# A change to a kernel

A Trainium2 kernel in Tile. Each change is traced through the code before it is run; then its result is given, and at the end why.

## The inputs

From the reference program:

~~~python
D_MODEL = 1024
BATCH = 1
SEQ = 1024
DEPTH = 2
DEC_BATCH = 8
DEC_SEQ = 4
PAST_LEN = 1024
PAGE_SIZE = 128
R_HEADS = 8
R_HEAD_DIM = 64
R_WIDTH = R_HEADS * R_HEAD_DIM
DECAY_LORA = 64
ICLR_LORA = 64
GATE_LORA = 128
SHIFT_W = 3 * R_WIDTH + DECAY_LORA + ICLR_LORA + GATE_LORA
A_HEADS = 8
KV_HEADS = 2
HEAD_DIM = 64
Q_WIDTH = A_HEADS * HEAD_DIM
KV_WIDTH = KV_HEADS * HEAD_DIM
GROUP = A_HEADS // KV_HEADS
WINDOW = 128
BLOCK = 128
ROPE_THETA = 10000.0
ATTN_SCALE = HEAD_DIM ** -0.5
IN_W = SHIFT_W + Q_WIDTH + 2 * KV_WIDTH + 2 * D_MODEL
D_FF = 4 * D_MODEL
ALPHA = (2 * DEPTH) ** 0.25
BETA = (8 * DEPTH) ** -0.25
LN_EPS = 1e-5
GN_EPS = 64e-5
kernel_name = 'rwkv7_swa_sink_gated_hybrid_step'
_drawn_inputs = setup_inputs
def setup_inputs(seed: int = 0) -> dict:
    key = jax.random.key(seed)
    ks = iter(jax.random.split(key, 32))
    f32 = jnp.float32
    nrm = lambda shape, s: jax.random.normal(next(ks), shape, f32) * s
    L = DEPTH
    wbuf = min(WINDOW, PAST_LEN)
    return {
        'x_prompt': nrm((BATCH, SEQ, D_MODEL), 1.0),
        'x_sample': nrm((DEC_BATCH, DEC_SEQ, D_MODEL), 1.0),
        'state_wkv': nrm((L, DEC_BATCH, R_HEADS, R_HEAD_DIM, R_HEAD_DIM), 0.5),
        'state_shift': nrm((L, DEC_BATCH, SHIFT_W), 1.0),
        'cache_k_win': nrm((L, DEC_BATCH, wbuf, KV_HEADS, HEAD_DIM), 1.0),
        'cache_v_win': nrm((L, DEC_BATCH, wbuf, KV_HEADS, HEAD_DIM), 1.0),
        'w_in': nrm((L, D_MODEL, IN_W), D_MODEL ** -0.5),
        'mu_shift': jax.random.uniform(next(ks), (L, SHIFT_W), f32),
        'decay_base': jax.random.uniform(next(ks), (L, R_WIDTH), f32, -6.0, -1.0),
        'decay_up': nrm((L, DECAY_LORA, R_WIDTH), 0.5 * DECAY_LORA ** -0.5),
        'iclr_base': nrm((L, R_WIDTH), 0.1),
        'iclr_up': nrm((L, ICLR_LORA, R_WIDTH), 0.5 * ICLR_LORA ** -0.5),
        'gate_up': nrm((L, GATE_LORA, R_WIDTH), GATE_LORA ** -0.5),
        'k_k': 0.85 + nrm((L, R_WIDTH), 0.05),
        'k_a': 1.0 + nrm((L, R_WIDTH), 0.05),
        'r_k': nrm((L, R_HEADS, R_HEAD_DIM), 0.1),
        'lnx_g': 1.0 + nrm((L, R_WIDTH), 0.05),
        'lnx_b': nrm((L, R_WIDTH), 0.02),
        'sinks': nrm((L, A_HEADS), 0.5),
        'w_br_rwkv': nrm((L, R_WIDTH, D_MODEL), BETA * R_WIDTH ** -0.5),
        'w_br_attn': nrm((L, Q_WIDTH, D_MODEL), BETA * Q_WIDTH ** -0.5),
        'w_out': nrm((L, D_MODEL, D_MODEL), BETA * D_MODEL ** -0.5),
        'ln1_g': 1.0 + nrm((L, D_MODEL), 0.05),
        'ln1_b': nrm((L, D_MODEL), 0.02),
        'w_ff_up': nrm((L, D_MODEL, D_FF), D_MODEL ** -0.5),
        'w_ff_down': nrm((L, D_FF, D_MODEL), BETA * D_FF ** -0.5),
        'ln2_g': 1.0 + nrm((L, D_MODEL), 0.05),
        'ln2_b': nrm((L, D_MODEL), 0.02),
    }
def setup_inputs(seed=0):
    import zlib
    import numpy as np
    out = dict(_drawn_inputs(seed))
    spreads = {}
    factors = {'r_k': 3.251, 'lnx_g': 8.0, 'lnx_b': 34.963, 'sinks': 189.93, 'w_br_attn': 2.927}
    for name, (base, spread) in spreads.items():
        noise = np.random.default_rng([zlib.crc32(name.encode()), seed]).standard_normal(out[name].shape)
        drawn = base * np.exp(spread * noise) if base else spread * noise
        out[name] = __import__('jax').numpy.asarray(drawn.astype(out[name].dtype))
    for name, factor in factors.items():
        out[name] = (out[name] * factor).astype(out[name].dtype)
    return out
~~~

## The kernel

This version passes the check below. Parts that the changes do not touch are left out, as marked.

~~~python
import math
from collections import deque
from contextlib import ExitStack
import numpy as np
import concourse.bass as bass
import concourse.tile as tile
from concourse import mybir
F32 = mybir.dt.float32
F32R = mybir.dt.float32r
I32 = mybir.dt.int32
AF = mybir.ActivationFunctionType
ALU = mybir.AluOpType
AX = mybir.AxisListType
L = 2
DM = 1024
TP = 1024
NB, NS = 8, 4
T = TP + NB * NS
KD = DM // 128
CH = [(0, 384), (384, 384), (768, 288)]
# ... lines 21 to 27 left out
Z_WA, Z_GD = 0, 1
Z_K, Z_R, Z_V = 2, 6, 10
Z_Q, Z_AK, Z_AV = 14, 18, 19
Z_GR, Z_GA = 20, 28
P_MU, P_KK, P_KA, P_RK, P_IB = 0, 14, 18, 22, 26
P_L1G, P_L1B, P_L2G, P_L2B = 30, 38, 46, 54
P_SINK, P_SINKS, P_DB, P_N = 62, 70, 71, 75
class Slots:
    def __init__(self, pool, name, n, nm):
        self.pool, self.name, self.nm = pool, name, nm
        self.free = [deque(range(n)) for _ in CH]
    def get(self, c, dtype=F32):
        j = self.free[c].popleft()
        tag = f"{self.name}{c}_{j}"
        t = self.pool.tile([128, CH[c][1]], dtype, tag=tag, name=self.nm(tag))
        return Slot(t, self, c, j)
class Slot:
# ... lines 45 to 49 left out
    def put(self):
        self.pool.free[self.c].append(self.j)
class Step:
    def __init__(self, l, pr, ci):
        self.l, self.pr, self.ci = l, pr, ci
        self.c0, self.n = CH[ci]
        self.np_ = min(self.n, TP - self.c0)
        self.nb = self.np_ // 128
        self.smp = self.np_ < self.n
class Kern:
    def __init__(self, tc, i, o, ctx):
        self.tc, self.nc, self.i, self.o = tc, tc.nc, i, o
        nc = tc.nc
# ... lines 63 to 69 stand in the diff
        self.pv = pool("psv", 1, space=bass.MemoryType.PSUM)
        self.pc = pool("psc", 3, space=bass.MemoryType.PSUM)
        self.dr = pool("dram", 1, space=bass.MemoryType.DRAM)
        self.n = 0
        def const(name, shape):
            t = self.cp.tile(list(shape), F32, tag=name, name=name)
            nc.sync.dma_start(out=t, in_=i[name])
            return t
        self.ident = const("ident", (128, 128))
        self.ones = const("ones", (128, 128))
        self.hsel = const("hsel", (128, 32))
# ... lines 81 to 94 stand in the diff
        return f"{s}_{self.n}"
    def ps(self, pool, tag):
        return pool.tile([128, 512], F32, tag=tag, name=self.nm(tag))
    def wload(self, src):
        nc = self.nc
        raw = self.rp.tile([128, 1024], F32, tag="raw", name=self.nm("raw"))
        nc.sync.dma_start(out=raw, in_=src)
        w = self.wp.tile([128, 2, 8, 128], F32R, tag="w", name=self.nm("w"))
        wf = w.rearrange("p a k c -> p a (k c)")
        nc.scalar.copy(wf[:, 0, :], raw)
        nc.vector.tensor_tensor(wf[:, 1, :], raw, wf[:, 0, :].bitcast(F32), op=ALU.subtract)
        return w
    def gemm(self, w, k0, rhs, n):
        nc = self.nc
        p = self.ps(self.mm, "mm")
        nk = len(rhs)
        for k in range(nk):
            hi, lo = rhs[k]
            wh, wl = w[:, 0, k0 + k, :], w[:, 1, k0 + k, :]
            for j, (a, b) in enumerate(((wh, hi), (wh, lo), (wl, hi))):
                nc.tensor.matmul(p[:, :n], lhsT=a, rhs=b[:, :n], start=(k == 0 and j == 0),
                                 stop=(k == nk - 1 and j == 2))
        return p
    def split(self, src, hi, lo):
        self.nc.scalar.copy(hi, src)
        self.nc.vector.tensor_tensor(lo, src, hi.bitcast(F32), op=ALU.subtract)
    def xr(self, c):
        return [(self.x[k][c][0].t, self.x[k][c][1].t) for k in range(KD)]
    def newton(self, pool, v, shape):
        nc = self.nc
        y = pool.tile(list(shape), F32, tag="nwy", name=self.nm("nwy"))
        u = pool.tile(list(shape), F32, tag="nwu", name=self.nm("nwu"))
        nc.vector.tensor_scalar(y.bitcast(I32), v.bitcast(I32), -0.5, MAGIC, op0=ALU.mult, op1=ALU.add)
        for _ in range(3):
            nc.vector.tensor_tensor(u, y, y, op=ALU.mult)
            nc.vector.scalar_tensor_tensor(u, u, -0.5, v, op0=ALU.mult, op1=ALU.mult)
            nc.vector.scalar_tensor_tensor(y, u, 1.5, y, op0=ALU.add, op1=ALU.mult)
        return y
    def layer_norm(self, tmp, small, acc, c, gcol, bcol, out=None):
        nc, par = self.nc, self.par
        c0, n = CH[c]
# ... lines 136 to 153 left out
        pv = self.ps(self.pg, "g")
# ... lines 155 to 168 left out
        pr = self.ps(self.pg, "g")
        for bi, (b, m) in enumerate(blks):
            nc.tensor.matmul(pr[:, b:b + m], lhsT=rb[0:m, bi, :], rhs=self.ident[0:m, 0:m], start=True, stop=True)
        for k in range(KD):
# ... lines 173 to 175 left out
            if out is None:
                hi, lo = self.outer.get(c, F32R), self.outer.get(c, F32R)
# ... lines 178 to 185 left out
    def attention(self, l):
        nc, tc, i, o = self.nc, self.tc, self.i, self.o
        with ExitStack() as ctx:
            ap = ctx.enter_context(tc.tile_pool(name=f"att{l}", bufs=1))
            ap2 = ctx.enter_context(tc.tile_pool(name=f"att2{l}", bufs=2))
# ... lines 191 to 206 left out
            def rope(zt, dst, scale):
                w = self.wload(i["w_in"][l, zt])
                raw = ap2.tile([128, T], F32, tag="qraw", name=self.nm("qraw"))
# ... lines 210 to 301 left out
            for g in range(2):
                sc = self.ps(self.pg, "g")
# ... lines 304 to 308 left out
                nc.tensor.matmul(sc[:, 128:160], lhsT=qs[:, 4 * g:4 * g + 4].rearrange("p e a c d -> p (e a c d)"),
                                 rhs=kf[:, TP:T], start=True, stop=True)
                p = softmax([sc[:, 0:160]], amask_s[:, g, :], self.par[:, P_SINKS:P_SINKS + 1], 160, 1)
                pt = self.ps(self.pg, "g")
                nc.tensor.transpose(pt[:, 0:128], p[:, 0, 0:128], self.ident)
                nc.tensor.transpose(pt[0:32, 128:256], p[:, 0, 128:160], self.ident)
                pT = ap3.tile([128, 512], F32, tag="pT", name=self.nm("pT"))
                nc.scalar.copy(pT[:, 0:128], pt[:, 0:128])
                nc.scalar.copy(pT[0:32, 128:256], pt[0:32, 128:256])
                for kv in range(2):
                    r = slice(64 * kv, 64 * kv + 64)
# ... lines 320 to 323 left out
                        b = 4 * g + b4
                        nc.tensor.matmul(po[r, b * 16:b * 16 + 16], lhsT=vc[:, b, r],
                                         rhs=pT[:, 32 * b4 + 16 * kv:32 * b4 + 16 * kv + 16],
                                         start=False, stop=(b4 == 3))
            ys = ap.tile([128, 4, 32], F32, tag="ys", name=self.nm("ys"))
# ... lines 329 to 334 stand in the diff
        for ci, (c0, n) in enumerate(CH):
            p = self.gemm(w, 0, self.xr(ci), n)
# ... lines 337 to 342 stand in the diff
            self.b1 = b1 = ctx.enter_context(tc.tile_pool(name=f"rw{l}", bufs=1))
            self.b2 = b2 = ctx.enter_context(tc.tile_pool(name=f"rw2{l}", bufs=2))
            self.b3 = ctx.enter_context(tc.tile_pool(name=f"rw3{l}", bufs=3))
            self.rd = ctx.enter_context(tc.tile_pool(name=f"rwd{l}", bufs=2, space=bass.MemoryType.DRAM))
# ... lines 347 to 404 stand in the diff
                    self.step_inv(steps[j + 1])
                if st.smp:
                    self.step_sample(st)
                self.step_post(st)
                if j + 2 < 12:
                    prep(j + 2)
                if st.ci == 2:
# ... lines 412 to 419 stand in the diff
        nc = self.nc
        c0, n = CH[ci]
        np_ = min(n, TP - c0)
        mu = self.par[:, P_MU + zt:P_MU + zt + 1]
        cz, shout = self.cz, self.shout
        nc.scalar.activation(out=out[:, :n], in_=p[:, :n], func=AF.Copy, scale=self.omu[:, zt:zt + 1])
        prev = self.zero1 if ci == 0 else cz[:, zt, ci - 1:ci]
        nc.vector.scalar_tensor_tensor(out[:, 1:np_], p[:, 0:np_ - 1], mu, out[:, 1:np_], op0=ALU.mult, op1=ALU.add)
        nc.vector.scalar_tensor_tensor(out[:, 0:1], prev, mu, out[:, 0:1], op0=ALU.mult, op1=ALU.add)
        last = cz[:, zt, ci:ci + 1] if ci < 2 else shout[:, zt, 0:1]
        nc.scalar.copy(last, p[:, np_ - 1:np_])
        if np_ < n:
            bt = lambda a: a[:, np_:n].rearrange("p (b t) -> p b t", b=8)
            nc.vector.scalar_tensor_tensor(bt(out)[:, :, 1:4], bt(p)[:, :, 0:3], mu, bt(out)[:, :, 1:4],
                                           op0=ALU.mult, op1=ALU.add)
            nc.vector.scalar_tensor_tensor(bt(out)[:, :, 0], self.ssh[:, zt, :], mu, bt(out)[:, :, 0],
                                           op0=ALU.mult, op1=ALU.add)
            nc.scalar.copy(shout[:, zt, 1:9], bt(p)[:, :, 3])
    def step_prep(self, st):
# ... lines 439 to 448 stand in the diff
        pl = t1("sg")
        nc.scalar.activation(out=pl[:, :n], in_=pw[:, :n], func=AF.Sigmoid, bias=pcol(P_DB))
        nc.vector.tensor_tensor_scan(pl[:, :np_], self.smask[:, :np_], pl[:, :np_], 0.0, op0=ALU.mult, op1=ALU.add)
        if smp:
            nc.vector.tensor_tensor_scan(pl[:, np_:n], self.smask[:, 384:416], pl[:, np_:n], 0.0,
                                         op0=ALU.mult, op1=ALU.add)
        pa = g()
        nc.tensor.matmul(pa[:, :n], lhsT=self.lup[64:128, fcol], rhs=self.la[64:128, c0:c0 + n], start=True, stop=True)
        a = t1("a")
        nc.scalar.activation(out=a[:, :n], in_=pa[:, :n], func=AF.Sigmoid, bias=pcol(P_IB))
        nch = np_ // 64
        eL = t1("eL", (128, 390), b3)
        st.eLp = eLp = eL[:, :nch * 65].rearrange("p (c t) -> p c t", t=65)
# ... lines 462 to 468 left out
                                 func=AF.Exp, scale=-C_DECAY)
        enL = t1("enL")
        nc.scalar.activation(out=enL[:, :n], in_=pl[:, :n], func=AF.Exp, scale=C_DECAY)
        rkk = st.rkk = t1("rkk", (128, 3, 256), b3)
        bk = t1("bk", (128, 3, 256))
# ... lines 474 to 482 stand in the diff
        nc.scalar.activation(out=sq[:, :n], in_=zk[:, :n], func=AF.Square, scale=pcol(P_KK))
        pn = g()
        for b in range(3):
            nc.tensor.matmul(pn[:, b * 32:b * 32 + 32], lhsT=sq[:, b * 128:b * 128 + 128], rhs=self.hsel,
# ... lines 487 to 489 left out
        rs = self.newton(b1, v.rearrange("p a b -> p (a b)"), (128, 6))
        rb = t1("sq")
        nc.vector.tensor_copy(rb.rearrange("p (b c) -> p b c", c=64), rs.unsqueeze(2).to_broadcast([128, 6, 64]))
        pb = g()
        for b in range(nb):
# ... lines 495 to 499 left out
        nc.vector.scalar_tensor_tensor(kk[:, :n], zk[:, :n], pcol(P_KK), pb[:, :n], op0=ALU.mult, op1=ALU.mult)
        mid = lambda t: t[:, 0:nb, 64:192].rearrange("p b (e c) -> p b e c", e=2)
        outer = lambda t: t[:, 0:nb, :].rearrange("p b (f c) -> p b f c", f=4)[:, :, 0:4:3, :]
        ch = lambda t: t[:, :np_].rearrange("p (b e c) -> p b e c", b=nb, e=2)
# ... lines 504 to 510 left out
        nc.scalar.activation(out=a[:, :n], in_=a[:, :n], func=AF.Identity, scale=pcol(P_KA), bias=self.oka[:, pr:pr + 1])
        km = a
        nc.vector.tensor_tensor(km[:, :n], zk[:, :n], a[:, :n], op=ALU.mult)
        nc.vector.tensor_tensor(mid(bk), ch(bb), ch(enL), op=ALU.mult)
        nc.vector.tensor_tensor(outer(bk), ch(km), ch(enL), op=ALU.mult)
# ... lines 516 to 524 stand in the diff
        pd = t1("sq")
        if smp:
            nc.gpsimd.memset(pd[:, n:384], 0.0)
        nc.vector.scalar_tensor_tensor(pd[:, :n], zr[:, :n], pcol(P_RK), km[:, :n], op0=ALU.mult, op1=ALU.mult)
        pn = g()
        for b in range(3):
            nc.tensor.matmul(pn[:, b * 32:b * 32 + 32], lhsT=pd[:, b * 128:b * 128 + 128], rhs=self.hsel,
                             start=True, stop=True)
# ... lines 533 to 539 stand in the diff
                pa = g()
# ... lines 541 to 551 stand in the diff
        vt = st.vt = t1("vt", (128, 3, 128), b3)
        nc.scalar.copy(vt[:, 0:nb, :].rearrange("p b c -> p (b c)"), pt[:, :np_])
        if smp:
            nc.gpsimd.memset(vt[:, 2, :], 0.0)
            pt = g()
            nc.tensor.transpose(pt[0:32, 0:128], zv[:, np_:n], self.ident)
            nc.scalar.copy(vt[0:32, 2, :], pt[0:32, 0:128])
        bkt = st.bkt = t1("bkt", (128, 3, 256), b2)
        for b in range(nb):
            pt = g()
            for e in range(2):
# ... lines 563 to 631 stand in the diff
        yt = st.yt = t1("yt", (128, 3, 128), b2)
        if st.smp:
            nc.gpsimd.memset(yt[:, 2, :], 0.0)
        cc = lambda: self.ps(self.pc, "c")
        hs = lambda h: slice(64 * h, 64 * h + 64)
        for b in range(nb):
            for e in range(2):
                Pb = 64 if e == 0 else 0
                B, K = slice(Pb, Pb + 64), slice(64 - Pb, 128 - Pb)
                S0, S1 = S[e], S[1 - e]
                es = slice(e * 128, e * 128 + 128)
                sav = t1("sav", (128, 128), b3)
                nc.gpsimd.tensor_copy(sav[K, :], vt[K, b, :])
                ecol = eLp[:, 2 * b + e, 64:65]
                sd = t1("sd", (128, 128), b2)
                nc.gpsimd.tensor_scalar(sd, S0, ecol, None, op0=ALU.mult)
# ... lines 648 to 665 stand in the diff
                nc.scalar.copy(yt[K, b, :], stt[K, 0:128])
    def step_post(self, st):
        nc, t1, b1, b2 = self.nc, self.t1, self.b1, self.b2
        yt, vt, lnx, nb, n, np_ = st.yt, st.vt, st.lnx, st.nb, st.n, st.np_
        gg = t1("gg")
        nc.sync.dma_start(out=gg[:, :n], in_=self.d_gg[st.l][st.pr, :, st.c0:st.c0 + n])
# ... lines 672 to 674 left out
        nc.vector.tensor_reduce(out=mu, in_=y6, op=ALU.add, axis=AX.X)
        nc.vector.tensor_scalar(mu, mu, 1.0 / 64, None, op0=ALU.mult)
        b6 = lambda t: t.unsqueeze(2).to_broadcast([128, 6, 64])
# ... lines 678 to 681 left out
        nc.vector.tensor_reduce(out=va, in_=sq.rearrange("p (g c) -> p g c", c=64), op=ALU.add, axis=AX.X)
        nc.vector.tensor_scalar(va, va, 1.0 / 64, GN_EPS, op0=ALU.mult, op1=ALU.add)
        rs = self.newton(b1, va, (128, 6))
        nc.vector.tensor_tensor(y6, y6, b6(rs), op=ALU.mult)
        lb = lambda j: lnx[:, j, :].unsqueeze(1).to_broadcast([128, 3, 128])
        nc.vector.tensor_tensor(yt, yt, lb(0), op=ALU.mult)
        nc.vector.tensor_tensor(yt, yt, lb(1), op=ALU.add)
        bo = t1("gsq")
        nc.gpsimd.tensor_tensor(bo.rearrange("p (g c) -> p g c", c=64), vt.rearrange("p b (h c) -> p (b h) c", h=2),
                                b6(st.rk), op=ALU.mult)
        nc.vector.tensor_tensor(yf, yf, bo, op=ALU.add)
# ... lines 693 to 699 left out
    def step_sample(self, st):
        nc, i, o, t1, b1, b2 = self.nc, self.i, self.o, self.t1, self.b1, self.b2
        l, pr, rkks, bks, vt, yt, eLs = st.l, st.pr, st.rkks, st.bks, st.vt, st.yt, st.eLs
        cc = lambda: self.ps(self.pc, "c")
        vv = lambda: self.ps(self.pv, "v")
        hs = lambda h: slice(64 * h, 64 * h + 64)
        K, B = slice(0, 32), slice(32, 64)
        Ss = t1("Ss", (128, 8, 128))
# ... lines 708 to 711 left out
        for h in range(2):
            pa = cc()
# ... lines 714 to 734 left out
        stt = cc()
# ... lines 736 to 739 left out
        rn = t1("rn", (128, 128), b2)
        nc.vector.tensor_scalar(rn[B, :], stt[B, 0:128], -1.0, None, op0=ALU.mult)
        sa = cc()
        for h in range(2):
            nc.tensor.matmul(sa[B, hs(h)], lhsT=Xs[B, h, :], rhs=rn[B, hs(h)], start=True, stop=True)
        sav = t1("savs", (64, 128))
# ... lines 746 to 756 left out
        for q in range(2):
# ... lines 758 to 763 left out
            pv = pS.rearrange("p (b c) -> p b c", b=4)
# ... lines 765 to 769 left out
    def mix(self, l, inner, small):
        nc, i = self.nc, self.i
        xf = [[inner.get(c) for c in range(3)] for _ in range(KD)]
        for k in range(KD):
            for c in range(3):
                hi, lo = self.x[k][c]
                nc.vector.tensor_tensor(xf[k][c].f, hi.f, lo.f, op=ALU.add)
        def load(src, pool):
            y = [[None] * 3 for _ in range(4)]
            for k in range(4):
                for c, (c0, n) in enumerate(CH):
                    raw, hi, lo = inner.get(c), pool.get(c, F32R), pool.get(c, F32R)
                    nc.sync.dma_start(out=raw.f, in_=src[k, :, c0:c0 + n])
                    self.split(raw.f, hi.t, lo.t)
                    raw.put()
                    y[k][c] = (hi, lo)
            return y
# ... lines 787 to 824 left out
        ws = [self.wload(i["w_out"][l, m]) for m in range(5, 8)]
# ... lines 826 to 832 left out
    def ff(self, l, inner, small):
# ... lines 834 to 836 left out
        def up(w, h, f, c):
            n = CH[c][1]
            p = self.gemm(w, 0, self.xr(c), n)
            z, hi, lo = inner.get(c), inner.get(c, F32R), inner.get(c, F32R)
# ... lines 841 to 844 left out
            h[f, c] = (hi, lo)
        def down(w, h, m, c, gi):
            n = CH[c][1]
            p = self.gemm(w, (m % 2) * 4, [(h[f, c][0].t, h[f, c][1].t) for f in range(G)], n)
            a = acc[m][c].f
            if gi == 0:
                hi, lo = self.x[m][c]
                nc.vector.scalar_tensor_tensor(a, hi.f, ALPHA, p[:, :n], op0=ALU.mult, op1=ALU.add)
                nc.vector.scalar_tensor_tensor(a, lo.f, ALPHA, a, op0=ALU.mult, op1=ALU.add)
            else:
                nc.vector.tensor_tensor(a, a, p[:, :n], op=ALU.add)
        for gi in range(ng):
            h = {}
            if gi == 0:
                ws = [self.wload(i["w_up"][l, f]) for f in range(3)]
                for c in range(3):
                    for f in range(3):
                        up(ws[f], h, f, c)
            for f in range(3 if gi == 0 else 0, G):
                w = self.wload(i["w_up"][l, gi * G + f])
                for c in range(3):
                    up(w, h, f, c)
            last = gi == ng - 1
            if last:
                for r in self.x:
                    for a, b in r:
                        a.put()
                        b.put()
                self.x = [[None] * 3 for _ in range(KD)]
                ws = [self.wload(i["w_down"][l, gi, mp]) for mp in range(4)]
            for mp in range(0 if last else 4):
                w = self.wload(i["w_down"][l, gi, mp])
                for m in (2 * mp, 2 * mp + 1):
                    for c in range(3):
                        down(w, h, m, c, gi)
            for c in range(3):
                if last:
                    for m in range(KD):
                        down(ws[m // 2], h, m, c, gi)
# ... lines 884 to 886 left out
                if last:
                    self.layer_norm(inner, small, [acc[k][c] for k in range(KD)], c, P_L2G, P_L2B,
                                    out=self.o["y"] if l == L - 1 else None)
    def run(self):
        nc, tc, i = self.nc, self.tc, self.i
        self.x = [[None] * 3 for _ in range(KD)]
        for c, (c0, n) in enumerate(CH):
            for k in range(KD):
                raw = self.rp.tile([128, 1024], F32, tag="raw", name=self.nm("raw"))
                nc.sync.dma_start(out=raw[:, :n], in_=i["x"][k, :, c0:c0 + n])
                self.x[k][c] = (self.outer.get(c, F32R), self.outer.get(c, F32R))
                self.split(raw[:, :n], self.x[k][c][0].t, self.x[k][c][1].t)
# ... lines 899 to 906 stand in the diff
                self.ff(l, inner, sp)
def build(tc, i, o):
    with ExitStack() as ctx:
        Kern(tc, i, o, ctx).run()
def constants():
    c = {}
    f = np.float32
    c["ident"] = np.eye(128, dtype=f)
    c["ones"] = np.full((128, 128), 1.0 / DM, f)
    hs = np.zeros((128, 32), f)
    hs[:64, 0] = 1
    hs[64:, 1] = 1
    c["hsel"] = hs
    s = np.concatenate([np.arange(384) % 64, np.arange(32) % 4])
    c["smask"] = np.broadcast_to((s != 0).astype(f), (128, 416))
    s = np.arange(64)
    le, lt = (s[:, None] <= s[None]).astype(f), (s[:, None] < s[None]).astype(f)
    gm = np.zeros((128, 2, 128), f)
    for e in range(2):
        Pb = 64 if e == 0 else 0
        Pk = 64 - Pb
        gm[:, e, Pk:Pk + 64] = np.concatenate([le, le])
        gm[Pk:Pk + 64, e, Pb:Pb + 64] = lt
        gm[Pb:Pb + 64, e, Pb:Pb + 64] = -lt
    c["gmask"] = gm.reshape(128, 256)
    s = np.arange(32)
    same = s[:, None] // 4 == s[None] // 4
# ... lines 934 to 945 stand in the diff
    am = np.full((4, 2, 4, 4, 2, 160), NEG, f)
    for b4 in range(4):
        for t in range(4):
            for g in range(2):
# ... lines 950 to 952 left out
    c["amask_s"] = am.reshape(128, 2, 160)
    pos = np.concatenate([np.arange(TP), np.tile(1024 + np.arange(NS), NB)]).astype(f)
    half = 32
    inv = (np.float64(10000.0) ** (-(np.arange(half).astype(f) / f(half)).astype(np.float64))).astype(f)
    ang = (pos[None, :] * inv[:, None]).astype(f)
    co, si = np.cos(ang.astype(np.float64)).astype(f), np.sin(ang.astype(np.float64)).astype(f)
    c["cos"] = np.tile(co, (4, 1))
    c["sin"] = np.concatenate([-si, si, -si, si], 0)
    return {k: np.ascontiguousarray(v) for k, v in c.items()}
def layout(v):
    v = {k: np.asarray(a) for k, a in v.items()}
    d = constants()
    x = np.concatenate([v["x_prompt"][0], v["x_sample"].reshape(NB * NS, DM)], 0)
    d["x"] = x.T.reshape(KD, 128, T)
    cols = [np.arange(1536, 1792)]
    for base in (512, 0, 1024):
        cols += [np.arange(base, base + 512)]
    qh = lambda h: np.arange(1792 + 64 * h, 1792 + 64 * h + 64)
# ... lines 971 to 974 left out
    tiles = lambda w, m: w.reshape(L, -1, 128, m, 128).transpose(0, 3, 2, 1, 4)
    d["w_in"] = tiles(v["w_in"][:, :, cols], 36).reshape(L, 36, 128, 1024)
# ... lines 977 to 985 left out
    par = np.zeros((L, 128, P_N), np.float32)
# ... lines 987 to 1003 left out
    lnx = np.stack([v["lnx_g"].reshape(L, 4, 128), v["lnx_b"].reshape(L, 4, 128)], 2)
# ... lines 1005 to 1016 left out
def unlayout(r, zc):
    y = r["y"].reshape(DM, T).T
    pw = r["p_wkv"].reshape(L, 1, 8, 64, 64).transpose(0, 1, 2, 4, 3)
# ... lines 1020 to 1026 left out
    return tuple(np.ascontiguousarray(a) for a in outs)
# ... lines 1028 to 1039 left out
~~~

## The check

Each version is built for the chip and then run in the instruction-level simulator with its race detector on. The run must end, and the outputs must be finite and agree with the reference within bounds. A version can fail by a data race, a semaphore race, a deadlock, NaN or inf, wrong values, a read of memory that it has not written, or a refusal by the build. The simulator fills memory that was never written with NaN and refuses most reads of bytes that still belong to an earlier tile. Tile gives a tile its slot at its first write; tiles of one tag take their slots in the order in which the code first writes them, while other ready work may be reordered; a deadlock over slots is found when the kernel is built. The race detector takes semaphore waits and drains, with what follows from them, as order. Queue order serves between TensorE's matmuls and transposes, except in the row-tile case below; on another engine it does not order a compute instruction's write after an earlier compute instruction's read, whatever the distance. It also counts as data races, when nothing orders them, two engines on one PSUM bank and 32-partition quadrant, reads included; two matmuls from different row tiles of one tiling mode into one bank and quadrant; and two Pool instructions in which different Q7 cores both read or both write the same 16 partitions, the cores being counted from each operand's start partition. A wait on an engine's compute instruction covers its earlier compute instructions. Most reads of SBUF or PSUM bytes last written under another tensor's name are refused, padding included.

## Change 1, to the kernel above

~~~diff
--- before.py
+++ after.py
@@ -63,7 +63,7 @@
         pool = lambda name, bufs, **k: ctx.enter_context(tc.tile_pool(name=name, bufs=bufs, **k))
         self.cp = pool("const", 1)
         self.xp = pool("xpool", 1)
-        self.wp = pool("wpool", 4)
+        self.wp = pool("wpool", 3)
         self.rp = pool("rawpool", 2)
         self.mm = pool("psmm", 2, space=bass.MemoryType.PSUM)
         self.pg = pool("psg", 2, space=bass.MemoryType.PSUM)
@@ -81,14 +81,24 @@
         self.smask = const("smask", (128, 416))
         self.gmask = const("gmask", (128, 256))
         self.gmask_s = const("gmask_s", (64, 64))
+        self.xinit = {nb: const(f"xinit{nb}", (32 * nb, 8, 16)) for nb in (2, 3)}
+        self.m16 = const("m16", (128, 32))
         self.bmask2 = const("bmask2", (64, 8))
         self.zero1 = self.cp.tile([128, 1], F32, tag="zero1", name="zero1")
         nc.vector.memset(self.zero1, 0.0)
         self.outer = Slots(self.xp, "x", 2 * KD, self.nm)
+        z = self.rp.tile([128, 1024], F32, tag="raw", name="zz")[:, 0:192]
+        nc.vector.memset(z, 0.0)
+        self.scX = []
+        for k in range(2):
+            t = self.dr.tile([6, 4, 32, 32], F32, tag=f"scX{k}", name=f"scX{k}")
+            nc.sync.dma_start(out=t.rearrange("g h s t -> (h s) g t"), in_=z.rearrange("p (g t) -> p g t", g=6))
+            self.scX.append(t)
         dt = lambda name, shape: self.dr.tile(list(shape), F32, tag=name, name=name)
         self.d_ya = [dt(f"d_ya{l}", (4, 128, T)) for l in range(L)]
         self.d_yr = [dt(f"d_yr{l}", (4, 128, T)) for l in range(L)]
         self.d_gg = [dt(f"d_gg{l}", (4, 128, T)) for l in range(L)]
+        self.d_z = [dt(f"d_z{l}", (14, 128, T)) for l in range(L)]
         self.d_g = [dt(f"d_g{l}", (16, 128, T)) for l in range(L)]
     def nm(self, s):
         self.n += 1
@@ -329,6 +339,8 @@
             nc.vector.tensor_copy(ys.rearrange("p i (b t) -> p i b t", b=8),
                                   po[:, 0:128].rearrange("p (b i t) -> p i b t", b=8, i=4))
             nc.sync.dma_start(out=self.d_ya[l][:, :, TP:T].rearrange("i p t -> p i t"), in_=ys)
+            for z in (Z_WA, Z_K, Z_R, Z_V, Z_GD):
+                self.project(l, z)
     def gate(self, l, m, pool):
         nc = self.nc
         w = self.wload(self.i["w_in"][l, Z_GR + m])
@@ -337,6 +349,29 @@
             s = pool.tile([128, 384], F32, tag="gs", name=self.nm("gs"))
             nc.scalar.activation(out=s[:, :n], in_=p[:, :n], func=AF.Sigmoid)
             nc.sync.dma_start(out=self.d_g[l][m, :, c0:c0 + n], in_=s[:, :n])
+    def layer_consts(self, l, ctx):
+        nc, tc, i, par = self.nc, self.tc, self.i, self.par
+        self.lp = ctx.enter_context(tc.tile_pool(name=f"lay{l}", bufs=1))
+        t1 = lambda *a, **k: self.t1(*a, pool=self.lp, **k)
+        self.ssh = t1("ssh", (128, 14, 8))
+        nc.sync.dma_start(out=self.ssh, in_=i["shift_fm"][l])
+        self.shout = t1("shout", (128, 14, 9))
+        self.cz = t1("cz", (128, 14, 2))
+        self.omu = t1("omu", (128, 14))
+        nc.vector.tensor_scalar(self.omu, par[:, P_MU:P_MU + 14], -1.0, 1.0, op0=ALU.mult, op1=ALU.add)
+        self.la = t1("la", (128, T))
+    def project(self, l, zt):
+        nc = self.nc
+        w = self.wload(self.i["w_in"][l, zt])
+        for ci, (c0, n) in enumerate(CH):
+            p = self.gemm(w, 0, self.xr(ci), n)
+            z = self.t1("z", pool=self.lp, bufs=2)
+            self.shift(p, zt, ci, z)
+            if zt == Z_WA:
+                nc.scalar.activation(out=self.la[0:64, c0:c0 + n], in_=z[0:64, :n], func=AF.Tanh)
+                nc.gpsimd.tensor_copy(self.la[64:128, c0:c0 + n], z[64:128, :n])
+            else:
+                nc.sync.dma_start(out=self.d_z[l][zt, :, c0:c0 + n], in_=z[:, :n])
     def rwkv(self, l):
         nc, tc, i, o, par = self.nc, self.tc, self.i, self.o, self.par
         with ExitStack() as ctx:
@@ -347,58 +382,32 @@
             t1 = self.t1
             self.lup = t1("lup", (128, 512))
             nc.sync.dma_start(out=self.lup, in_=i["lora_up"][l])
-            self.ssh = t1("ssh", (128, 14, 8))
-            nc.sync.dma_start(out=self.ssh, in_=i["shift_fm"][l])
-            self.shout = t1("shout", (128, 14, 9))
-            self.cz = t1("cz", (128, 14, 2))
-            self.omu = t1("omu", (128, 14))
-            nc.vector.tensor_scalar(self.omu, par[:, P_MU:P_MU + 14], -1.0, 1.0, op0=ALU.mult, op1=ALU.add)
             self.oka = t1("oka", (128, 4))
             nc.vector.tensor_scalar(self.oka, par[:, P_KA:P_KA + 4], -1.0, 1.0, op0=ALU.mult, op1=ALU.add)
-            self.la = t1("la", (128, T))
-            gup = t1("Nt", (128, 1024))
-            nc.sync.dma_start(out=gup[:, 0:512], in_=i["gate_up"][l])
-            wa, wg = self.wload(i["w_in"][l, Z_WA]), self.wload(i["w_in"][l, Z_GD])
-            for ci, (c0, n) in enumerate(CH):
-                p = self.gemm(wa, 0, self.xr(ci), n)
-                z = t1("z", pool=b2)
-                self.shift(p, Z_WA, ci, z)
-                nc.scalar.activation(out=self.la[0:64, c0:c0 + n], in_=z[0:64, :n], func=AF.Tanh)
-                nc.gpsimd.tensor_copy(self.la[64:128, c0:c0 + n], z[64:128, :n])
-            for ci, (c0, n) in enumerate(CH):
-                p = self.gemm(wg, 0, self.xr(ci), n)
-                z = t1("z", pool=b2)
-                self.shift(p, Z_GD, ci, z)
-                nc.scalar.activation(out=z[:, :n], in_=z[:, :n], func=AF.Sigmoid)
-                for pr in range(4):
-                    pG = self.ps(self.pg, "g")
-                    nc.tensor.matmul(pG[:, :n], lhsT=gup[:, pr * 128:pr * 128 + 128], rhs=z[:, :n], start=True, stop=True)
-                    gg = t1("gg")
-                    nc.scalar.copy(gg[:, :n], pG[:, :n])
-                    nc.sync.dma_start(out=self.d_gg[l][pr, :, c0:c0 + n], in_=gg[:, :n])
-            gates = list(range(16))
+            jobs = [lambda z=z: self.project(l, z) for p in range(1, 4) for z in (Z_K + p, Z_R + p, Z_V + p)]
+            jobs += [lambda m=m: self.gate(l, m, b1) for m in range(16)]
             steps = [Step(l, pr, ci) for pr in range(4) for ci in range(3)]
             pw = {}
             def prep(j):
                 st = steps[j]
                 if st.pr not in pw:
-                    ws = [self.wload(i["w_in"][l, z + st.pr]) for z in (Z_K, Z_R, Z_V)]
                     lnx = t1("lnx", (128, 2, 128), b2)
                     nc.sync.dma_start(out=lnx, in_=i["lnx"][l, st.pr])
-                    S = [t1("S", (128, 128), self.b2, bufs=4) for _ in range(2)]
+                    S = [t1("S", (128, 128), b2, bufs=4) for _ in range(2)]
                     for s in S:
                         nc.gpsimd.memset(s, 0.0)
-                    pw[st.pr] = (ws, lnx, S)
-                st.w, st.lnx, st.S = pw[st.pr]
+                    pw[st.pr] = (lnx, S)
+                st.lnx, st.S = pw[st.pr]
                 self.step_prep(st)
-            def gate(k=1):
+            def more(k):
                 for _ in range(k):
-                    if gates:
-                        self.gate(l, gates.pop(0), b1)
+                    if jobs:
+                        jobs.pop(0)()
             prep(0)
             self.step_inv(steps[0])
             prep(1)
-            gate(2)
+            self.gate_low_rank(l)
+            more(2)
             for j, st in enumerate(steps):
                 self.step_chain(st)
                 if j + 1 < 12:
@@ -412,8 +421,22 @@
                     for h in range(2):
                         r = slice(64 * h, 64 * h + 64)
                         nc.sync.dma_start(out=o["p_wkv"][l, st.pr, r, :], in_=st.S[0][r, r])
-                gate(1 if j < 10 else 2)
+                more(2)
             nc.sync.dma_start(out=o["shift"][l], in_=self.shout)
+    def gate_low_rank(self, l):
+        nc, t1 = self.nc, self.t1
+        gup = t1("Ss", (128, 1024))
+        nc.sync.dma_start(out=gup[:, 0:512], in_=self.i["gate_up"][l])
+        for ci, (c0, n) in enumerate(CH):
+            z = t1("zk", pool=self.b2)
+            nc.sync.dma_start(out=z[:, :n], in_=self.d_z[l][Z_GD, :, c0:c0 + n])
+            nc.scalar.activation(out=z[:, :n], in_=z[:, :n], func=AF.Sigmoid)
+            for pr in range(4):
+                pG = self.ps(self.pg, "g")
+                nc.tensor.matmul(pG[:, :n], lhsT=gup[:, pr * 128:pr * 128 + 128], rhs=z[:, :n], start=True, stop=True)
+                gg = t1("gg")
+                nc.scalar.copy(gg[:, :n], pG[:, :n])
+                nc.sync.dma_start(out=self.d_gg[l][pr, :, c0:c0 + n], in_=gg[:, :n])
     def t1(self, tag, shape=(128, 384), pool=None, **k):
         return (pool or self.b1).tile(list(shape), F32, tag=tag, name=self.nm(tag), **k)
     def shift(self, p, zt, ci, out):
@@ -439,10 +462,12 @@
         nc, par, t1, b1, b2, b3 = self.nc, self.par, self.t1, self.b1, self.b2, self.b3
         pr, ci = st.pr, st.ci
         c0, n, np_, nb, smp = st.c0, st.n, st.np_, st.nb, st.smp
-        wk, wr, wv = st.w
+        def load(tag, zt):
+            z = t1(tag, pool=b1 if zt == Z_V else b2)
+            nc.sync.dma_start(out=z[:, :n], in_=self.d_z[st.l][zt + pr, :, c0:c0 + n])
+            return z
         fcol = slice(128 * pr, 128 * pr + 128)
         pcol = lambda c: par[:, c + pr:c + pr + 1]
-        xr = self.xr(ci)
         g = lambda: self.ps(self.pg, "g")
         pw = g()
         nc.tensor.matmul(pw[:, :n], lhsT=self.lup[0:64, fcol], rhs=self.la[0:64, c0:c0 + n], start=True, stop=True)
@@ -474,9 +499,7 @@
         if smp:
             rkks = st.rkks = t1("rkks", (128, 64))
             bks = st.bks = t1("bks", (128, 64))
-        p = self.gemm(wk, 0, xr, n)
-        zk = t1("z", pool=b2)
-        self.shift(p, Z_K + pr, ci, zk)
+        zk = load("zk", Z_K)
         sq = t1("sq")
         if smp:
             nc.gpsimd.memset(sq[:, n:384], 0.0)
@@ -516,9 +539,7 @@
         if smp:
             nc.vector.tensor_tensor(bks[:, 32:64], bb[:, np_:n], enL[:, np_:n], op=ALU.mult)
             nc.vector.tensor_tensor(bks[:, 0:32], km[:, np_:n], enL[:, np_:n], op=ALU.mult)
-        p = self.gemm(wr, 0, xr, n)
-        zr = t1("z", pool=b2)
-        self.shift(p, Z_R + pr, ci, zr)
+        zr = load("zr", Z_R)
         nc.vector.tensor_tensor(outer(rkk), ch(zr), e4[:, :, :, 1:65], op=ALU.mult)
         if smp:
             nc.vector.tensor_tensor(bt(rkks, 0), bt(zr, np_), eLs[:, :, 1:5], op=ALU.mult)
@@ -533,7 +554,7 @@
         st.rk = t1("stok", (128, 6), b3)
         nc.vector.tensor_copy(st.rk.rearrange("p (b h) -> p b h", h=2),
                               pn[:, 0:96].rearrange("p (b c) -> p b c", c=32)[:, :, 0:2])
-        A = st.A = t1("A", (128, 3, 4, 128), b3)
+        A = st.A = t1("A", (128, 2, 3, 2, 128), b3)
         for b in range(nb):
             for h in range(2):
                 r = slice(64 * h, 64 * h + 64)
@@ -541,11 +562,9 @@
                 for e in range(2):
                     nc.tensor.matmul(pa[:, e * 128:e * 128 + 128], lhsT=bk[r, b, e * 128:e * 128 + 128],
                                      rhs=rkk[r, b, e * 128:e * 128 + 128], start=True, stop=True)
-                nc.vector.tensor_tensor(A[:, b, h::2, :], pa[:, 0:256].rearrange("p (e c) -> p e c", e=2),
+                nc.vector.tensor_tensor(A[:, :, b, h, :], pa[:, 0:256].rearrange("p (e c) -> p e c", e=2),
                                         self.gmask.rearrange("p (e c) -> p e c", e=2), op=ALU.mult)
-        p = self.gemm(wv, 0, xr, n)
-        zv = t1("z", pool=b2)
-        self.shift(p, Z_V + pr, ci, zv)
+        zv = load("zv", Z_V)
         pt = g()
         for b in range(nb):
             nc.tensor.transpose(pt[:, b * 128:b * 128 + 128], zv[:, b * 128:b * 128 + 128], self.ident)
@@ -563,69 +582,84 @@
                 nc.tensor.transpose(pt[:, e * 128:e * 128 + 128], bk[:, b, e * 128:e * 128 + 128], self.ident)
             nc.scalar.copy(bkt[:, b, :], pt[:, 0:256])
     def step_inv(self, st):
-        nc, i, t1 = self.nc, self.i, self.t1
+        nc, t1, b2 = self.nc, self.t1, self.b2
         nb, A = st.nb, st.A
-        R = nb * 8
-        scN = self.rd.tile([24, 32, 32], F32, tag="scN", name=self.nm("scN"))
-        scX = self.rd.tile([24, 32, 32], F32, tag="scX", name=self.nm("scX"))
-        blk = lambda e, q: (slice((64 if e == 0 else 0) + 32 * q, (64 if e == 0 else 0) + 32 * q + 32),
-                            slice((e * 2 + q) * nb * 2, (e * 2 + q + 1) * nb * 2))
+        bh = nb * 2
+        R = bh * 8
+        scN = self.rd.tile([6, 2, 64, 64], F32, tag="scN", name=self.nm("scN"))
+        scX = self.scX[st.ci % 2]
+        half = lambda e: 1 - e
+        hp = lambda e: slice(64 * half(e), 64 * half(e) + 64)
+        for e in range(2):
+            nc.sync.dma_start(out=scN[0:bh, half(e)].rearrange("g s t -> s g t"),
+                              in_=A[hp(e), e, 0:nb, :, hp(e)].rearrange("p b h t -> p (b h) t"))
+        Nm = t1("Nm", (128, 6, 32))
         for e in range(2):
             for q in range(2):
-                ps_, rw = blk(e, q)
-                for h in range(2):
-                    nc.sync.dma_start(out=scN[rw].rearrange("(b h) s t -> s b h t", h=2)[:, :, h, :],
-                                      in_=A[ps_, 0:nb, 2 * e + h, ps_])
-        Nt = t1("Nt", (128, 1024))
-        Xt = t1("Xt", (128, 8, 32))
-        pd2 = t1("pd2", (128, 8, 32))
-        nc.sync.dma_start(out=Xt[0:4 * R], in_=i["xinit24" if R == 24 else "xinit16"])
-        for gq in range(4):
-            nc.sync.dma_start(out=Nt[gq * R:(gq + 1) * R, :], in_=scN[0:R].rearrange("r s t -> r (s t)"))
-        nc.vector.memset(Nt[0:4 * R, 0:1024:33], 1.0)
-        N3 = Nt.rearrange("p (s t) -> p s t", s=32)
-        for k in range(1, 32):
-            m = k // 4 + 1
-            nc.vector.tensor_tensor(pd2[0:4 * R, 0:m, 0:k + 1], Xt[0:4 * R, 0:m, 0:k + 1],
-                                    N3[0:4 * R, 0:k + 1, k].unsqueeze(1).to_broadcast([4 * R, m, k + 1]), op=ALU.mult)
-            nc.vector.tensor_reduce(out=Xt[0:4 * R, 0:m, k], in_=pd2[0:4 * R, 0:m, 0:k + 1], op=ALU.add, axis=AX.X)
-        for gq in range(4):
-            nc.sync.dma_start(out=scX[0:R].rearrange("r (c g) t -> g r c t", g=4)[gq], in_=Xt[gq * R:(gq + 1) * R])
-        T1 = t1("T1", (128, 3, 2, 32))
+                ps_ = slice(64 * half(e) + 32 * q, 64 * half(e) + 32 * q + 32)
+                nc.gpsimd.tensor_tensor(Nm[ps_, 0:bh], A[ps_, e, 0:nb, :, ps_].rearrange("p b h t -> p (b h) t"),
+                                        self.m16[ps_].unsqueeze(1).to_broadcast([32, bh, 32]), op=ALU.mult)
+        Nt = t1("Nt", (128, 256), b2)
+        Xt = t1("Xt", (128, 8, 16), b2)
+        pd = t1("pd2", (128, 8, 16), b2)
+        for gq in range(2):
+            src = bass.AP(tensor=scN.tensor, offset=scN.offset, ap=[[4096, bh * 2], [1040, 4], [64, 16], [1, 16]])
+            nc.sync.dma_start(out=Nt[gq * R:(gq + 1) * R, :], in_=src)
+        nc.gpsimd.tensor_copy(Xt[0:2 * R], self.xinit[nb][0:2 * R])
+        nc.vector.memset(Nt[0:2 * R, 0:256:17], 1.0)
+        N3 = Nt.rearrange("p (s t) -> p s t", s=16)
+        for k in range(1, 16):
+            m = k // 2 + 1
+            nc.vector.tensor_tensor(pd[0:2 * R, 0:m, 0:k + 1], Xt[0:2 * R, 0:m, 0:k + 1],
+                                    N3[0:2 * R, 0:k + 1, k].unsqueeze(1).to_broadcast([2 * R, m, k + 1]), op=ALU.mult)
+            nc.vector.tensor_reduce(out=Xt[0:2 * R, 0:m, k], in_=pd[0:2 * R, 0:m, 0:k + 1], op=ALU.add, axis=AX.X)
+        for gq in range(2):
+            dst = bass.AP(tensor=scX.tensor, offset=scX.offset + 32 * gq,
+                          ap=[[1024, bh * 4], [528, 2], [64, 8], [1, 16]])
+            nc.sync.dma_start(out=dst, in_=Xt[gq * R:(gq + 1) * R])
+        D = t1("D", (128, 6, 32))
+        nc.sync.dma_start(out=D[:, 0:bh], in_=scX[0:bh].rearrange("g h s t -> (h s) g t"))
+        DT = t1("DT", (128, 6, 32))
+        nc.vector.transpose(out=DT[:, 0:bh], in_=D[:, 0:bh])
+        pW = self.ps(self.pv, "v")
+        grp = [slice(32 * a, 32 * a + 32) for a in range(4)]
+        for j in range(bh):
+            for r in grp:
+                nc.tensor.matmul(pW[r, j * 32:j * 32 + 32], lhsT=Nm[r, j, :], rhs=DT[r, j, :], start=True, stop=True)
+        Wt = t1("Wt", (128, 6, 32))
+        nc.vector.tensor_copy(Wt[:, 0:bh].rearrange("p j c -> p (j c)"), pW[:, 0:bh * 32])
+        pX = self.ps(self.pv, "v")
+        for j in range(bh):
+            for r in grp:
+                nc.tensor.matmul(pX[r, j * 32:j * 32 + 32], lhsT=Wt[r, j, :], rhs=D[r, j, :], start=True, stop=True)
         for e in range(2):
             for q in range(2):
-                ps_, rw = blk(e, q)
-                for h in range(2):
-                    nc.sync.dma_start(out=A[ps_, 0:nb, 2 * e + h, ps_],
-                                      in_=scX[rw].rearrange("(b h) s t -> s b h t", h=2)[:, :, h, :])
-            ps_, _ = blk(e, 0)
-            for b in range(nb):
-                nc.vector.transpose(out=T1[ps_, b], in_=A[ps_, b, 2 * e:2 * e + 2, ps_])
+                r = grp[2 * half(e) + q]
+                nc.vector.tensor_tensor(A[r, e, 0:nb, :, r], D[r, 0:bh].rearrange("p (b h) t -> p b h t", h=2),
+                                        pX[r, 0:bh * 32].rearrange("p (b h t) -> p b h t", h=2, t=32), op=ALU.add)
+        T1 = t1("DT", (128, 6, 32))
+        for e in range(2):
+            r = grp[2 * half(e)]
+            nc.vector.transpose(out=T1[r, 0:bh], in_=A[r, e, 0:nb, :, r])
         pW = self.ps(self.pv, "v")
+        for j in range(bh):
+            for e in range(2):
+                lo, hi = grp[2 * half(e)], grp[2 * half(e) + 1]
+                nc.tensor.matmul(pW[hi, j * 32:j * 32 + 32], lhsT=A[lo, e, j // 2, j % 2, hi], rhs=T1[lo, j, :],
+                                 start=True, stop=True)
+        Wt = t1("Wt", (128, 6, 32))
         for e in range(2):
-            lo, _ = blk(e, 0)
-            hi, _ = blk(e, 1)
-            for b in range(nb):
-                for h in range(2):
-                    nc.tensor.matmul(pW[hi, (b * 2 + h) * 32:(b * 2 + h) * 32 + 32], lhsT=A[lo, b, 2 * e + h, hi],
-                                     rhs=T1[lo, b, h, :], start=True, stop=True)
-        Wt = t1("Wt", (128, 3, 2, 32))
+            hi = grp[2 * half(e) + 1]
+            nc.vector.tensor_copy(Wt[hi, 0:bh].rearrange("p j c -> p (j c)"), pW[hi, 0:bh * 32])
+        pX = self.ps(self.pv, "v")
+        for j in range(bh):
+            for e in range(2):
+                lo, hi = grp[2 * half(e)], grp[2 * half(e) + 1]
+                nc.tensor.matmul(pX[lo, j * 32:j * 32 + 32], lhsT=Wt[hi, j, :], rhs=A[hi, e, j // 2, j % 2, hi],
+                                 start=True, stop=True)
         for e in range(2):
-            hi, _ = blk(e, 1)
-            nc.vector.tensor_copy(Wt[hi, 0:nb].rearrange("p b h c -> p (b h c)"), pW[hi, 0:nb * 64])
-        pX = self.ps(self.pv, "v")
-        for e in range(2):
-            lo, _ = blk(e, 0)
-            hi, _ = blk(e, 1)
-            for b in range(nb):
-                for h in range(2):
-                    nc.tensor.matmul(pX[lo, (b * 2 + h) * 32:(b * 2 + h) * 32 + 32], lhsT=Wt[hi, b, h, :],
-                                     rhs=A[hi, b, 2 * e + h, hi], start=True, stop=True)
-        for e in range(2):
-            lo, _ = blk(e, 0)
-            hi, _ = blk(e, 1)
-            nc.vector.tensor_copy(A[lo, 0:nb, 2 * e:2 * e + 2, hi],
-                                  pX[lo, 0:nb * 64].rearrange("p (b h c) -> p b h c", b=nb, h=2))
+            lo, hi = grp[2 * half(e)], grp[2 * half(e) + 1]
+            nc.vector.tensor_copy(A[lo, e, 0:nb, :, hi], pX[lo, 0:bh * 32].rearrange("p (b h c) -> p b h c", h=2, c=32))
     def step_chain(self, st):
         nc, t1, b2, b3 = self.nc, self.t1, self.b2, self.b3
         A, vt, rkk, bkt, eLp, S, nb = st.A, st.vt, st.rkk, st.bkt, st.eLp, st.S, st.nb
@@ -648,18 +682,18 @@
                 stt = cc()
                 nc.tensor.matmul(stt[:, 0:128], lhsT=rkk[:, b, es], rhs=S0, start=True, stop=False)
                 for h in range(2):
-                    nc.tensor.matmul(stt[B, hs(h)], lhsT=A[K, b, 2 * e + h, B], rhs=vt[K, b, hs(h)],
+                    nc.tensor.matmul(stt[B, hs(h)], lhsT=A[K, e, b, h, B], rhs=vt[K, b, hs(h)],
                                      start=False, stop=(h == 1))
                 rn = t1("rn", (128, 128), b2)
                 nc.vector.tensor_scalar(rn[B, :], stt[B, 0:128], -1.0, None, op0=ALU.mult)
                 sa = cc()
                 for h in range(2):
-                    nc.tensor.matmul(sa[B, hs(h)], lhsT=A[B, b, 2 * e + h, B], rhs=rn[B, hs(h)], start=True, stop=True)
+                    nc.tensor.matmul(sa[B, hs(h)], lhsT=A[B, e, b, h, B], rhs=rn[B, hs(h)], start=True, stop=True)
                 nc.vector.tensor_copy(sav[B, :], sa[B, 0:128])
                 pS = cc()
                 nc.tensor.matmul(pS[:, 0:128], lhsT=bkt[:, b, es], rhs=sav, start=True, stop=True)
                 for h in range(2):
-                    nc.tensor.matmul(stt[K, hs(h)], lhsT=A[:, b, 2 * e + h, K], rhs=sav[:, hs(h)], start=False, stop=(h == 1))
+                    nc.tensor.matmul(stt[K, hs(h)], lhsT=A[:, e, b, h, K], rhs=sav[:, hs(h)], start=False, stop=(h == 1))
                 for h in range(2):
                     r = hs(h)
                     nc.vector.scalar_tensor_tensor(S1[r, r], pS[r, r], ecol[r, :], sd[r, r], op0=ALU.mult, op1=ALU.add)
@@ -899,8 +933,10 @@
         for l in range(L):
             self.par = self.cp.tile([128, P_N], F32, tag=f"par{l}", name=f"par{l}")
             nc.sync.dma_start(out=self.par, in_=i["par"][l])
-            self.attention(l)
-            self.rwkv(l)
+            with ExitStack() as ctx:
+                self.layer_consts(l, ctx)
+                self.attention(l)
+                self.rwkv(l)
             with tc.tile_pool(name=f"in{l}", bufs=1) as ip, tc.tile_pool(name=f"sm{l}", bufs=1) as sp:
                 inner = Slots(ip, f"i{l}_", 20, self.nm)
                 self.mix(l, inner, sp)
@@ -934,12 +970,15 @@
     le, lt = (same & (s[:, None] <= s[None])).astype(f), (same & (s[:, None] < s[None])).astype(f)
     c["gmask_s"] = np.block([[le, lt], [le, -lt]])
     c["bmask2"] = ((np.arange(64)[:, None] % 32) // 4 == np.arange(8)[None]).astype(f)
-    for R in (24, 16):
-        x = np.zeros((4, R, 8, 32), f)
-        for g in range(4):
+    for nb in (2, 3):
+        x = np.zeros((2, 16 * nb, 8, 16), f)
+        for g in range(2):
             for cc in range(8):
-                x[g, :, cc, 4 * cc + g] = 1
-        c[f"xinit{R}"] = x.reshape(4 * R, 8, 32)
+                x[g, :, cc, 2 * cc + g] = 1
+        c[f"xinit{nb}"] = x.reshape(32 * nb, 8, 16)
+    m = np.zeros((4, 32, 32), f)
+    m[:, 0:16, 16:32] = 1
+    c["m16"] = m.reshape(128, 32)
     q, k = np.arange(128)[:, None], np.arange(256)[None]
     dist = q + 128 - k
     c["amask"] = np.where((dist >= 0) & (dist <= 128), 0.0, NEG).astype(f)
~~~

### Trace

1. The hunks, in order.
- `wpool` goes from 4 to 3 slots (tag "w").
- New constants `xinit2`, `xinit3`, `m16`; two DRAM tiles `scX0/1` zeroed from a "raw" tile; DRAM `d_z`.
- `attention` ends with five `project` calls.
- `layer_consts` moves `ssh`, `shout`, `cz`, `omu`, `la` into pool `lay{l}`; `project` stores shifted projections in `d_z`.
- `rwkv` gets a `jobs` list and `more(2)`; `gate_low_rank` uses tags "Ss", "zk", "gg", "g".
- `step_prep` loads "zk", "zr", "zv" from `d_z`; `A` becomes (128,2,3,2,128).
- `step_inv` is rewritten: 16-wide blocks, hand-built DRAM patterns, matmul groups into `pv` (one slot).
- `step_chain` re-indexes `A`; `run` wraps the layer in a stack; the constants are rebuilt.

2. Tag "w" with three slots. A weight tile is 2·8·128·4 = 8 KiB per partition. In `ff`, last group: `ws = [self.wload(i["w_down"][l, gi, mp]) for mp in range(4)]` asks for four tiles of tag "w". The readers follow in `for c in range(3): if last: for m in range(KD): down(ws[m // 2], h, m, c, gi)`.
- c=0: m=0,1 read ws[0]; m=2,3 ws[1]; m=4,5 ws[2]; m=6,7 ws[3].
- c=1 and c=2: the same four again, starting with ws[0].

ws[0] to ws[2] take the three slots. ws[3] needs a release, and the last readers of ws[0], ws[1], ws[2] are the gemms at c=2.

3. Can those c=2 gemms run before the c=0 gemm on ws[3]? Each gemm takes `p = self.ps(self.mm, "mm")`, one tag with two slots, first written in code order. The order is (c0,m0) … (c0,m5), (c0,m6), (c0,m7), (c1,m0) … (c2,m0). The tile for (c0,m6) is first written by a matmul with `lhsT` from ws[3]. The tile for (c2,m0) comes ten tiles later and cannot be written before it. The cycle:
- the write of ws[3] waits for the release of ws[0], ws[1] or ws[2];
- that release waits for gemm (c2,m1), (c2,m3) or (c2,m5);
- those gemms wait, by tag order on "mm", for gemm (c0,m6);
- gemm (c0,m6) reads ws[3].

With four slots all four tiles were live together and the cycle did not exist. The diff leaves `ff` unchanged, so three slots cannot hold them. This is a deadlock over slots on every schedule, found when the kernel is built.

4. Other users of "w". The first group's `ws = [... for f in range(3)]` holds three tiles, each read through c=2, and the fourth load waits only on earlier gemms; it fits exactly. `mix` has `ws = [... for m in range(5, 8)]`, also three; its readers are left out. `project` and `gate` hold one tile each.

5. Order of `d_z` writes and reads. Attention projects Z_WA, Z_K, Z_R, Z_V, Z_GD for pair 0. Jobs 0–8 are K,R,V for pairs 1–3; jobs 9–24 are the gates: 25 jobs, against 2 + 12·2 = 26 pops, so all run. `prep(j + 2)` precedes `more(2)` within a trip.
- prep(3), pair 1, at j=1 needs jobs 0–2; four are issued by then (the first `more(2)` and j=0).
- prep(6) at j=4 needs jobs 3–5; ten are issued.
- prep(9) at j=7 needs jobs 6–8; sixteen are issued.

Every load follows its store in the trace. Jobs also finish before the `shout` DMA, so all 14 columns are written.

6. Tags in `gate_low_rank`. "zk" in `b2` has two slots; prep(0) and prep(1) each took one, and both tiles are last read inside `step_prep`, which precedes the call. "Ss" (128,1024) equals (128,8,128) in size, and `gup` is released after its matmuls, before the first `step_sample` at j=2. `d_gg` is written here, ahead of the first `step_post` read.

7. Hand-built patterns, nb=3: bh=6, R=48. `scN` holds 6·2·4096 = 49152 elements. The source `[[4096,12],[1040,4],[64,16],[1,16]]` ends at 11·4096 + 3·1040 + 15·64 + 15 = 49151, the last element. It yields 48 rows of 256, matching `Nt[gq*48:(gq+1)*48]`. `scX` holds 6·4·1024 = 24576 elements. The destination for gq=1 ends at 32 + 23·1024 + 528 + 7·64 + 15 = 24575. Step 528 = 16·32+16 selects the second diagonal 16-block; rows are 2c+gq, so no element is named twice. The off-diagonal blocks keep the zeros of the opening DMA. For nb=2, groups 0–3 of `scN` are written and 8·4096 elements are read, which agree. `xinit3` is (96,8,16), equal to 2R rows.

8. PSUM in the new `step_inv`. `nc.tensor.matmul(pW[r, j*32:j*32+32], lhsT=Nm[r, j, :], rhs=DT[r, j, :])` runs four row tiles into one bank, but row tile a writes quadrant a only, so no bank and quadrant is shared across row tiles. In the second `pW`, e=0 reads rows 64–95 and writes quadrant 3; e=1 reads rows 0–31 and writes quadrant 1. In the last `pX`, rows 96–127 write quadrant 2 and rows 32–63 write quadrant 0. All matmuls are single with `start=True`, so cleared bits lose no partial sum. Each `pv` tile is drained by a VectorE instruction before the next is written, so one slot closes no cycle. "DT" and "Wt" are reused only after the matmuls that read the earlier tile.

9. Pool instructions. The four `Nm` multiplies each start at a different partition (64, 96, 0, 32) with 32 partitions, and read and write disjoint ranges; `m16[ps_]` is likewise disjoint within a call. Across calls the same ranges start at the same partitions and map to the same cores. The copy into `Xt[0:2*R]` starts at partition 0 for both operands. All operands are in SBUF, which GpSimd may access.

10. Values. For a block [[D1, N12],[0, D2]], `Nm` keeps rows 0–15, columns 16–31. `pW` = Nmᵀ·Dᵀ = (D·Nm)ᵀ, then `pX` = (D·Nm)·D, added to D, the same construction as the 32-to-64 level. Index `A[r, e, 0:nb, :, r]` with `half(e) = 1 - e` gives partitions 64–127 for e=0, as `Pb = 64` demands.

11. Space. `wpool` gives back 8 KiB. During attention `lay{l}` adds about 4.1 KiB for `la`, 3 KiB for "z" and about 1 KiB of small tiles, and the new constants add about 1.1 KiB, slightly more than is returned. The attention tiles are left out, so the total cannot be formed. The operands of `nc.vector.transpose(out=T1[r, 0:bh], in_=A[r, e, 0:nb, :, r])` differ in shape, (32,6,32) against (32,3,2,32), with equal element counts; the Trainium skill does not say whether the builder accepts that.

12. Weighing. The slot cycle of step 3 is certain and is met at build time, before any simulated race or wrong value. A refusal earlier in the build, from space in attention or from an operand shape in `step_inv`, is possible but not shown by the printed lines. The forecast is a deadlock on tag "w" in the last group of `ff`, four live weight tiles against three slots.

Verdict before the run: it deadlocks (chance of passing: 3 in 100).

### Result

The version deadlocked.

~~~text
DeadlockException: Deadlock detected!
Tile w_3013_17845 (needed by I-17846, InstTensorCopy from kernel.py::114) is waiting for a slot of tag 'w' of pool 'wpool' (bufs=3); all of that tag's slots are held by w_3007_17830, w_3009_17835, w_3011_17840.
Tile raw_3155_18634 (needed by I-18635, InstDMACopy from kernel.py::111) is waiting for a slot of tag 'raw' of pool 'rawpool' (bufs=2); all of that tag's slots are held by raw_3012_17843, raw_3148_18542.
If the tiles on a line above must be live at the same time, raise bufs= for their tag or give some of them another tag.
  line 1075, in kernel: with tile.TileContext(nc) as tc:
~~~

## Trying a fix

Step 3 found this cycle: w_3007, w_3009 and w_3011 are ws[0] to ws[2], w_3013 is ws[3], and raw_3012 waits to feed it. The raw_3155 line likely follows from that. The order must need only three live tiles, keeping `wpool` at 3.

~~~diff
--- before.py
+++ after.py
@@ -906,13 +906,14 @@
                         b.put()
                 self.x = [[None] * 3 for _ in range(KD)]
-                ws = [self.wload(i["w_down"][l, gi, mp]) for mp in range(4)]
-            for mp in range(0 if last else 4):
+            for mp in ((3,) if last else range(4)):
                 w = self.wload(i["w_down"][l, gi, mp])
                 for m in (2 * mp, 2 * mp + 1):
                     for c in range(3):
                         down(w, h, m, c, gi)
+            if last:
+                ws = [self.wload(i["w_down"][l, gi, mp]) for mp in range(3)]
             for c in range(3):
                 if last:
-                    for m in range(KD):
+                    for m in range(KD - 2):
                         down(ws[m // 2], h, m, c, gi)
                 for f in range(G):
~~~

In the last group, m=6 and m=7 finish for every chunk before the three kept tiles are loaded, so the third load waits only on earlier gemms. Each accumulator still gets its one addition before `layer_norm`, and no SBUF is added. The three tiles in `mix` fit. The remaining risk is what the deadlock hid: layer 1, the simulated races and values of the rewritten `step_inv`, and left-out lines. That leaves a pass likelier than not. Chance of passing: 69 in 100.

The patched version was refused by the build.

~~~text
ValueError: Unable to balance aps with more than 3 dims for APs Nt_530_2638 and scN_528_2630 with shapes [48, 16, 1, 16] and [12, 4, 16, 16]; aps [[256, 48], [16, 16], [1, 1], [1, 16]] and [[4096, 12], [1040, 4], [64, 16], [1, 16]]
  Generated at kernel.py:607
  line 1076, in kernel: with tile.TileContext(nc) as tc:
~~~

### A second try, on top of the first

The first fault is gone: no slot cycle is named, and a refusal it hid now shows. The message names an `Nt` pattern of 48 partitions by 256 and an `scN` source of [12, 4, 16, 16], so the DMA is the hand-built load of `step_inv` at nb=3. The steps 4096 (64·64 blocks), 1040 (diagonal 16-blocks), 64 and 1 merge nowhere, leaving four dims where three are allowed. Step 7 counted bounds and elements, never dims. The store into `scX` makes the same slip: steps 1024, 528, 64, 1. A repair needs one DMA per diagonal block d. Rows become d-major, so each DMA fills consecutive partitions; load and store must both use that order. `xinit` is the same for every row of one `gq`, so it stands.

~~~diff
--- before.py
+++ after.py
@@ -604,6 +604,8 @@
         pd = t1("pd2", (128, 8, 16), b2)
         for gq in range(2):
-            src = bass.AP(tensor=scN.tensor, offset=scN.offset, ap=[[4096, bh * 2], [1040, 4], [64, 16], [1, 16]])
-            nc.sync.dma_start(out=Nt[gq * R:(gq + 1) * R, :], in_=src)
+            for d in range(4):
+                r0 = gq * R + d * bh * 2
+                src = bass.AP(tensor=scN.tensor, offset=scN.offset + 1040 * d, ap=[[4096, bh * 2], [64, 16], [1, 16]])
+                nc.sync.dma_start(out=Nt[r0:r0 + bh * 2, :], in_=src)
         nc.gpsimd.tensor_copy(Xt[0:2 * R], self.xinit[nb][0:2 * R])
         nc.vector.memset(Nt[0:2 * R, 0:256:17], 1.0)
@@ -615,7 +617,9 @@
             nc.vector.tensor_reduce(out=Xt[0:2 * R, 0:m, k], in_=pd[0:2 * R, 0:m, 0:k + 1], op=ALU.add, axis=AX.X)
         for gq in range(2):
-            dst = bass.AP(tensor=scX.tensor, offset=scX.offset + 32 * gq,
-                          ap=[[1024, bh * 4], [528, 2], [64, 8], [1, 16]])
-            nc.sync.dma_start(out=dst, in_=Xt[gq * R:(gq + 1) * R])
+            for d in range(4):
+                r0 = gq * R + d * bh * 2
+                dst = bass.AP(tensor=scX.tensor, offset=scX.offset + 32 * gq + 1024 * (d // 2) + 528 * (d % 2),
+                              ap=[[2048, bh * 2], [64, 8], [1, 16]])
+                nc.sync.dma_start(out=dst, in_=Xt[r0:r0 + bh * 2])
         D = t1("D", (128, 6, 32))
         nc.sync.dma_start(out=D[:, 0:bh], in_=scX[0:bh].rearrange("g h s t -> (h s) g t"))
~~~

Each load now pairs [12, 16, 16] and each store [12, 8, 16] at nb=3, three dims on both sides. The last elements are still 49151 and 24575, and every row meets its own block in `scX`. The other new DMAs, through `scN`, `D` and `d_z`, have at most three dims. Sixteen smaller DMAs replace four, which adds ordering but no space. Hidden races or wrong values in `step_inv`, not yet simulated, are the main risk. Chance of passing: 66 in 100.

The patched version passed the check.

The run confirms that the cycle is gone and that the DMAs build with right values; the patched version was not run on a chip. The patch cures both faults and keeps `wpool` at 3. It gives up part of an overlap: in the last group, `layer_norm` of c=0 now follows m=6 and m=7 of all chunks. The store of `scX` was mended on the code alone: no message named it and no run tested that hunk alone. Two sentences of the tries say too much. The first two kept tiles can load while the gemms of m=6 and m=7 still run; only the third waits for the slot that those gemms free. One DMA per diagonal block is also not the only repair of the load: one DMA per 64-wide block, with steps 1040, 64 and 1, would have three dims too.

## Why change 1 failed

Two rules decide the case. Tiles that must be live together need as many slots of their tag; this comes from the message and from the code of `ff`. In the original kernel the fourth slot protected these lines. The deadlock message does not name the "mm" link; it follows from first writes keeping code order within a tag.

The second rule comes from the refusal after the first try: a DMA is built only if its two access patterns, once balanced against each other, have at most three dims each. A pattern can lie inside its tensor, count the right elements and still be refused. The original kernel read `scN` as whole blocks, `scN[0:R].rearrange("r s t -> r (s t)")`, which are contiguous. The change reads only diagonal 16-blocks, so the step between blocks becomes a dim of its own.

On a chip. The build stops while the instructions are being ordered, so no program exists and nothing reaches a chip.

The trace in hindsight. Steps 2 and 3 decided the first result: four live tiles, closed through the order of tag "mm". Step 7 missed the second fault: its bounds hold, and so do its counts for nb=3, but it took the four-dim patterns as fit for a DMA. Its count for nb=2 is false as well: 8·4096 elements are written, and each load reads 8·4·256 = 8192 of them, which does no harm. Step 4 left the readers in `mix` open; with three slots the patched version passes, so those lists fit. Step 11 left the space total and the operand shapes of the `T1` transpose open; the patched version builds with `lay{l}`, the new constants and that transpose unchanged, which settles both. The blocked "raw" slots were not foreseen, and they are gone with the cycle.

To carry over. When a change lowers `bufs` of a pool, go through every user of that tag, unchanged functions included, and count the tiles loaded as a list and then read in turn under an outer loop. Where the reads are held in code order, as by tag "mm" here, that count must not exceed the slots. For a DMA, above all one with a hand-built pattern, count the dims that do not merge on each side once the two are balanced, as well as the bounds and the elements.
